# A change to a kernel

A Trainium2 kernel in raw Bass. Each change is traced through the code before it is run; then its result is given, and at the end why.

## The inputs

From the reference program:

~~~python
D_MODEL = 1024
BATCH = 1
SEQ = 256
DEPTH = 2
GRID_W = 64
CTX_LEN = 256
HEAD_DIM = 64
N_SLOTS = D_MODEL // HEAD_DIM
CONV_CH = D_MODEL // 2
CONV_W = 3
NA_HEADS = N_SLOTS // 2
NA_ROWS = 8
NA_COLS = 16
SWA_HEADS = N_SLOTS // 2
SWA_KV_HEADS = max(1, SWA_HEADS // 4)
SWA_WINDOW = 128
BLOCK = 128
DIFF_HEADS = N_SLOTS // 4
D_FF = 256 * math.ceil(8 * D_MODEL / 3 / 256)
N_EXPERTS = 8
TOP_K = 2
D_FF_EXPERT = D_FF // 2
ROPE_THETA = 10000.0
EPS = 1e-6
NEG = -1e30
N_EVEN = (DEPTH + 1) // 2
N_ODD = DEPTH // 2
NA_W = NA_HEADS * HEAD_DIM
EV_Q = 3 * CONV_CH + NA_W
EV_KV = 2 * NA_W
EV_OUT = CONV_CH + NA_W
C_Q = SWA_HEADS * HEAD_DIM
C_KV = SWA_KV_HEADS * HEAD_DIM
D_QK = DIFF_HEADS * 2 * HEAD_DIM
D_V = DIFF_HEADS * 2 * HEAD_DIM
OD_Q = C_Q + D_QK
OD_KV = 2 * C_KV + D_QK + D_V
OD_OUT = C_Q + D_V
DEPTH_2 = 1
A_HEAD_DIM = 64
A_HEADS_PER_GROUP = 4
A_GROUPS = ((128, 1), (512, 4), (2048, 16))
A_HEADS = A_HEADS_PER_GROUP * len(A_GROUPS)
B_HEADS = 8
B_NOPE = 64
def setup_inputs(seed=0):
    out = dict(first_inputs(seed))
    for name, value in second_inputs(seed + 1).items():
        if name != "x":
            out[name + "_2"] = value
    return out
def setup_inputs(seed=0):
    import zlib
    import numpy as np
    out = dict(_drawn_inputs(seed))
    spreads = {}
    factors = {'ev_q_g': 8.0,
     'ev_k_g': 8.0,
     'ev_rpb': 8.0,
     'od_cq_g': 8.0,
     'od_ck_g': 8.0,
     'od_sink': 8.0,
     'od_dq_g': 8.0,
     'od_dk_g': 5.448,
     'od_lam_q1': 3.032,
     'od_lam_k2': 5.406,
     'b_gate_2': 8.0,
     'mla_q_norm_2': 3.251,
     'od_subln_g': 3.112}
    for name, (base, spread) in spreads.items():
        noise = np.random.default_rng([zlib.crc32(name.encode()), seed]).standard_normal(out[name].shape)
        drawn = base * np.exp(spread * noise) if base else spread * noise
        out[name] = jnp.asarray(drawn.astype(out[name].dtype))
    for name, factor in factors.items():
        out[name] = (out[name] * factor).astype(out[name].dtype)
    return out
~~~

## The kernel

This version passes the check below. Parts that the changes do not touch are left out, as marked.

~~~python
import math
from contextlib import ExitStack
import numpy as np
import concourse.bass as bass
from concourse import mybir
F32 = mybir.dt.float32
R32 = mybir.dt.float32r
U32 = mybir.dt.uint32
I32 = mybir.dt.int32
ALU = mybir.AluOpType
ACT = mybir.ActivationFunctionType
AX = mybir.AxisListType
D = 1024
# ... lines 14 to 16 left out
KT = D // 128
(IDN, SEL, ROPC, ROPS, RAC, RAS, RMC, RMS, COLM, IOT, REV, NCORE) = (
    0, 128, 384, 448, 512, 528, 544, 576, 608, 672, 680, 808)
IOTS, UPPER, ONES, NMOE = 0, 128, 256, 384
SWAM, DILM, NCONST = NCORE + NMOE, NCORE + NMOE + 512, NCORE + NMOE + 2048
# ... lines 22 to 58 left out
    col = np.arange(64)
    c0 = np.clip(col - 8, 0, 48)
# ... lines 61 to 81 left out
class Queue:
# ... lines 83 to 85 left out
    def __call__(self, fn, *waits, dma=None):
        t = Tok(self.name)
        self.cur.append((self.wanted(waits), fn, t, dma))
# ... lines 89 to 91 left out
    def wanted(self, waits):
        ws, todo = [], list(waits)
# ... lines 94 to 116 left out
    def last(self):
        return self.done
    def number(self, sem):
        n = 0
        for _, _, t, dma in walk(self.items):
# ... lines 122 to 124 left out
    def emit(self, eng, flag, items=None, seen=None):
        seen = {} if seen is None else seen
        for x in self.items if items is None else items:
# ... lines 128 to 130 left out
            if isinstance(x, Branch):
                steps = {}
                for _, _, t, dma in walk(x.items):
                    sm, v, by = (dma[0], dma[1], 16) if dma else (t.sem, t.val, 1)
# ... lines 135 to 160 left out
        self.items, self.waits = [], waits
# ... lines 162 to 167 left out
class Slot:
    def __init__(self, ap, sem=None):
        self.ap, self.sem, self.n, self._free, self.held = ap, sem, 0, [], False
    @property
    def free(self):
        return self._free
    @free.setter
    def free(self, toks):
        self._free, self.held = toks, False
class Ring:
    def __init__(self, slots):
        self.slots, self.at = slots, 0
    def take(self, hold=True):
        s = self.slots[self.at % len(self.slots)]
        self.at += 1
        assert not (hold and s.held)
        s.held = hold
        return s
# ... lines 186 to 189 left out
def _build(nc, ctx, I, cst_d, scr_d, out_d, stage):
    def sb(name, cols, dt=F32):
        return ctx.enter_context(nc.sbuf_tensor(name, [128, cols], dt))
    def sem(name):
        return ctx.enter_context(nc.semaphore(name))
    pe, act, dve, pool, sp = (Queue(n) for n in ("pe", "act", "dve", "pool", "sp"))
    engines = {"pe": pe, "act": act, "dve": dve, "pool": pool, "sp": sp}
    def dma(q, out, in_, s, count, *waits):
        q(lambda e: e.dma_start(out, in_).then_inc(s, 16), *waits, dma=(s, count))
        d = Tok("dma")
        d.sem, d.val = s, count
        return d
    def fence():
        return [q.last() for q in (pe, act, dve, pool)]
    open_phases = []
    def finish(flag=None):
        while open_phases:
            open_phases[-1].close()
        return _finish(nc, ctx, engines, h_t, hready, out_d, s_out, dma, sem, flag)
    cst = sb("cst", NCORE)
    ident = cst[:, IDN:IDN + 128]
    H = sb("H", 4 * D)
# ... lines 212 to 218 stand in the diff
    GBC = sb("GBC", 2048)
    SM = sb("SM", 320)
    EXPO = sb("EXPO", 2)
    growring = Ring([Slot(ctx.enter_context(nc.sbuf_tensor(f"GROW{i}", [5, 512], F32)), sem(f"s_grow{i}")) for i in range(2)])
    PS = [Slot(ctx.enter_context(nc.psum_tensor(f"ps{i}", [128, 512], F32))) for i in range(8)]
# ... lines 224 to 227 left out
    ring8 = Ring(PS)
# ... lines 229 to 233 left out
    s_bias = sem("s_bias")
# ... lines 235 to 237 left out
    class Phase:
        count = 0
        def __init__(self):
            self.stack = ExitStack()
            open_phases.append(self)
            Phase.count += 1
            self.name = f"ph{Phase.count}_"
            self.n = 0
        def __call__(self, cols, dt=F32, parts=128):
            self.n += 1
            return self.stack.enter_context(nc.sbuf_tensor(f"{self.name}{self.n}", [parts, cols], dt))[:, :]
        def pair(self, cols):
            return self(cols, R32), self(cols, R32)
        def slots(self, n, cols, dt=F32):
            return Ring([Slot(self(cols, dt)) for _ in range(n)])
# ... lines 253 to 272 stand in the diff
        return x.rearrange("p (k n) -> p k n", k=k)
    ahead = []
    def wload(src, k, n):
        s, p = rawring.take(), pairring.take()
# ... lines 277 to 279 left out
        t = dma(sp, v3(raw, k), src.rearrange("(k p) n -> p k n", p=128), s.sem, s.n, s.free)
        free = list(p.free)
# ... lines 282 to 285 left out
        s.free = [a, d]
# ... lines 287 to 289 left out
    def parts(src, dst, *waits):
        hi, lo = dst
        a = act(lambda e: e.activation(hi, src, ACT.Copy), *waits)
        d = dve(lambda e: e.tensor_tensor(lo, src, hi.bitcast(F32), ALU.subtract), a, *waits)
        return [a, d]
    def sub(x, *idx):
        return tuple(y[idx] for y in x)
    def mm3(out, L, R, start, stop, *waits):
# ... lines 298 to 301 left out
    def mm(out, lhsT, rhs, start, stop, *waits):
        return pe(lambda e: e.matmul(out, lhsT, rhs, start=start, stop=stop), *waits)
# ... lines 304 to 308 left out
    def ts(q, out, a, s1, op0, s2, op1, *waits):
        if op1 is None:
            return q(lambda e: e.tensor_scalar(out, a, s1, None, op0), *waits)
        return q(lambda e: e.tensor_scalar(out, a, s1, s2, op0, op1), *waits)
    def stt(out, a, s, b, op0, op1, *waits):
        return dve(lambda e: e.scalar_tensor_tensor(out=out, in0=a, scalar=s, in1=b, op0=op0, op1=op1), *waits)
    def af(out, in_, func, *waits, bias=None, scale=None, accum=None):
        kw = {}
        if bias is not None:
            kw["bias"] = bias
        if scale is not None:
            kw["scale"] = scale
        if accum is not None:
            kw["accum_out"] = accum
        return act(lambda e: e.activation(out, in_, func, **kw), *waits)
    def copy(q, out, in_, *waits):
        if q is act:
            return af(out, in_, ACT.Copy, *waits)
        return q(lambda e: e.tensor_copy(out, in_), *waits)
    turn = [0]
# ... lines 329 to 334 stand in the diff
    def load(q, out, in_, s, cell):
        cell[0] += 16
        return dma(q, out, in_, s, cell[0])
# ... lines 338 to 341 left out
    at = 0
    vec_loads = []
    for name, src, n in (
        ("c", I["c"][0], 8), ("cc", I["c_ctx"], 8), ("n1a", I["norm1_g"][0], 8), ("n1b", I["norm1_g"][1], 8),
        ("n2a", I["norm2_g"][0], 8), ("n2b", I["norm2_g"][1], 8), ("mixpre", I["norm_mix_pre_2"], 8),
        ("mlppre", I["norm_mlp_pre_2"], 8), ("conv", I["ev_conv_w"][0].rearrange("a b -> (a b)"), 12),
        ("qn", I["mla_q_norm_2"], 4), ("kvn", I["mla_kv_norm_2"], 2), ("sub", I["od_subln_g"][0], 1),
    ):
# ... lines 350 to 359 left out
    for n, (o, i_) in enumerate(vec_loads):
# ... lines 361 to 371 left out
    b0.free = [t_vt]
    sg = af(SM[:, 24:40], VT[:, 0:16], ACT.Silu, t_vt)
    t_st = parts(SM[:, 24:40].rearrange("p (v k) -> p k v", v=2), (STQ[:, :, 0:2], STQ[:, :, 2:4]), sg)
    def col(name, k=0):
        return VT[:, rows[name] + k:rows[name] + k + 1]
    modring = Ring(PS[5:6])
    def modulation(l, part, dst, banks, nv=2, rows=False, free=None):
        out, st = {}, {}
        def product(half, kh):
            at = part * D + half * 512
            w, tw, s = wload(I["ada_w"][l, kh * 512:kh * 512 + 512, at:at + 512], 4, 512)
            if kh == 0:
                st["b"] = modring.take()
                g = st["g"] = growring.take()
                g.n += 16
                st["bias"] = dma(pool, g.ap[4:5, :], I["ada_b"][l:l + 1, at:at + 512], g.sem, g.n, list(g.free))
            b = st["b"]
            for k in range(4):
                for i in range(2):
                    t = mm(b.ap[0:4, :], STQ[:, kh * 4 + k, :], w[i][:, k, :], kh + k + i == 0,
                           kh + k + i == 5, tw, t_st, b.free)
            s.free = [t]
            if kh == 1:
                g = st["g"]
                r = copy(dve, g.ap[0:4, :], b.ap[0:4, :], t, list(g.free))
                b.free = [r]
                st[half] = (g, [r, st["bias"]])
        def spread(half):
            g, ready = st[half]
# ... lines 401 to 420 left out
        return [lambda: product(0, 0), lambda: product(0, 1), third, lambda: product(1, 1), lambda: spread(1)], out
    SS = SM[:, 40:72]
    nss = [0]
# ... lines 424 to 442 stand in the diff
            b = ring6.take()
            for k in range(k0, k0 + 2):
                for t in range(2):
# ... lines 446 to 459 stand in the diff
            res.append(e)
# ... lines 461 to 467 stand in the diff
        return ((lambda k: sc[:, 2 * k + v:2 * k + v + 1]), (lambda k: sh[:, 2 * k + v:2 * k + v + 1]), [t] + tok)
    def head_norm(src, nh, hd, dst, ready, ss, sq, *waits):
        w = nh * hd
        a = af(sq[:, 0:w], src, ACT.Square, ready, *waits)
# ... lines 472 to 474 left out
        t2 = tt(dve, dst.rearrange("p (h d) -> p h d", d=hd), src.rearrange("p (h d) -> p h d", d=hd),
                ss[:, 0:nh].rearrange("p (h o) -> p h o", o=1).broadcast_to([128, nh, hd]), ALU.mult, r, *waits)
        return t2
    def attention(units, P, PT, after, filler=()):
        filler = list(filler)
        n = len(units)
        ps, pts = Ring([Slot(p) for p in P]), Ring([Slot(p) for p in PT])
        per = -(-len(filler) // max(n, 1)) if filler else 0
        def scores(u):
            u["P"] = []
            for i, (qs, keys) in enumerate(u["qk"]):
                b = ring5.take()
# ... lines 487 to 493 stand in the diff
                tot = at
                at = 0
                for kap, kn, mask in keys:
                    if mask is not None and not u.get("skew"):
# ... lines 498 to 547 left out
    def residual(dst, ps, g, tmp, *waits):
        t = tt(dve, tmp, ps, g, ALU.mult, *waits)
        t2 = tt(pool, dst, dst, tmp, ALU.add, t, *waits)
        return t, t2
    def proj(x, nt, K, src, n, ready, banks, last=True):
        bs = [banks.take() for _ in range(nt)]
        kc = 2048 // n
        for k0 in range(0, K, kc):
            m = min(kc, K - k0)
# ... lines 557 to 566 stand in the diff
    def feat(x, src, f0, m, ntok, ready, banks):
        w, tw, s = wload(src[:, f0 * 128:(f0 + m) * 128], KT, m * 128)
        per = 512 // ntok
        res = []
        for j in range(m):
            if j % per == 0:
                b = banks.take()
            o = (j % per) * ntok
            for k in range(KT):
                p = mm3(b.ap[:, o:o + ntok], sub(w, slice(None), k, slice(j * 128, (j + 1) * 128)),
                        sub(x, slice(None), k, slice(0, ntok)), k == 0, k == KT - 1, tw, ready, b.free)
            if j % per == per - 1 or j == m - 1:
                res.append((b, p))
        s.free = [p]
        return res
    hready = [t_h] * 4
    def out_proj(w_src, yT, yready, nt, gate, gtok, tmps, tmpfree):
        ends = [None] * nt
        for half in range(2):
            for t, (b, p) in enumerate(proj(yT, nt, KT, w_src[:, half * 512:half * 512 + 512], 512, yready, ring6)):
                tm = tmps[(half * nt + t) % len(tmps)]
                g = gate[:, (t // 2) * D + half * 512:(t // 2) * D + half * 512 + 512]
                t1, t2 = residual(h_t[t][:, half * 512:half * 512 + 512], b.ap[:, :], g, tm.ap, p, gtok, tm.free,
                                  tmpfree, hready[t])
                b.free = [t1]
                tm.free = [t2]
# ... lines 593 to 622 stand in the diff
    for i in range(2):
        for rr in range(2):
            for h in range(8):
# ... lines 626 to 642 stand in the diff
    def turn_all():
        while turns:
            turns.pop(0)()
    def turn_qk(which, t, xq, n_):
# ... lines 647 to 664 stand in the diff
            xq, ss, sq = xqr.take(), ssn.take(), sqr.take()
            n_ = head_norm(b.ap[:, :], 8, 64, xq.ap, p, ss.ap, sq.ap, xq.free, ss.free, sq.free, f0)
            b.free = [n_]
            ss.free = [n_]
# ... lines 669 to 685 stand in the diff
            bu.free = [e2]
            cv3 = CV.rearrange("p (s t) -> p s t", s=2)
            e3 = ts(dve, cv3, CU3[:, :, 0:256], VT[:, rows["conv"] + j:rows["conv"] + j + 1], ALU.mult, None, None,
# ... lines 689 to 697 left out
    f1 = fence()
    LA.close()
    LB = Phase()
    YNT = v3(LB.pair(2048), 4)
    P = [LB(512) for _ in range(4)]
# ... lines 703 to 708 stand in the diff
    fill = st_g1 + st_a + st_b
    NEGM, DEN = SM[:, 144:176], SM[:, 176:208]
    units = []
    y_ready = []
    def finish_tile(bank, den, tok, nh, hd, yslot, dstT, at, *waits):
# ... lines 714 to 717 left out
        bank.free = [e]
        return to_T(yslot, e, nh * hd // 128, dstT, at, *waits)
    def to_T(yslot, e, nchunk, dst, at, *waits):
# ... lines 721 to 723 left out
        yslot.free = [t]
        src = b.ap[:, 0:nchunk * 128].rearrange("p (c t) -> p c t", c=nchunk)
        r = parts(src, sub(dst, slice(None), slice(0, nchunk), slice(at, at + 128)), t, *waits)
        b.free = r
        return r
    for t in range(4):
        ob = oring.take(False)
# ... lines 731 to 743 stand in the diff
                if h == 7:
                    y_ready.append(finish_tile(ob, DEN[:, t * 8:t * 8 + 8], tok, 8, 64, yn_slots[t % 2],
                                               YNT, t * 128, f1))
            units.append(dict(skew=True, qk=[(q, keys)], v=v, o=ob.ap[:, h * 64:(h + 1) * 64], neg=[NEGM[:, n_:n_ + 1]],
                              den=[DEN[:, n_:n_ + 1]], pre=[qk_done, t_bm], done=done,
                              ofree=(lambda ob=ob, h=h: ob.free if h == 0 else None)))
    attention(units, P, PTb, f1, fill)
# ... lines 751 to 756 stand in the diff
    dep = [r_sh2["t"], r_sc2["t"]]
    f3 = fence()
    LB.close()
    L0.close()
    LF = Phase()
    AT4 = v3(LF.pair(4096), KT)
    LX = Phase()
    XS, TM = LX.slots(2, 1024), LX.slots(3, 512)
    gr = [mod_group("n2a", sh2, sc2, v, dep) for v in range(2)]
    a_ready = norm_T(h_t[0:2], hready[0:2], XS, TM, gr[0], AT4, 0, f3) + \
        norm_T(h_t[2:4], hready[2:4], XS, TM, gr[1], AT4, 256, f3)
    f4 = fence()
    LX.close()
    HID = v3(LF.pair(11 * 512), 11)
# ... lines 771 to 777 stand in the diff
    st3, r_sh2 = modulation(1, 3, sh2b, ring7)
    st4, r_sc2 = modulation(1, 4, sc2b, ring7)
    fill += st + st2 + st3 + st4
# ... lines 781 to 783 left out
    for blk in range(2):
        hid_ready = [None] * 11
        for f0_ in range(0, 11, 2):
# ... lines 787 to 791 left out
            for j in range(m):
                sl, th = SIL.take(), THD.take()
                e1 = af(sl.ap, r1[j][0].ap[:, :], ACT.Silu, r1[j][1], sl.free, f4)
# ... lines 795 to 802 left out
        for half in range(2):
            res = proj([sub(HID, slice(None), k) for k in range(11)], 4, 11,
                       I["ffn_w2"][0, blk * 1408:(blk + 1) * 1408, half * 512:half * 512 + 512], 512, hid_ready, ring7)
            for t, (b, p) in enumerate(res):
                tm = TMPS[t]
# ... lines 808 to 820 left out
    f5 = fence()
# ... lines 822 to 825 left out
    sh1, sc1, sh2, sc2 = sh1b, sc1b, sh2b, sc2b
    f5 = fence()
    LF.close()
# ... lines 829 to 840 stand in the diff
        dma(act, GAIN[:, i * 64:(i + 1) * 64], I[nm].broadcast_to([128, 64]), s_l1, c_l1[0], f5)
    for i, nm in enumerate(("od_lam_q1", "od_lam_k1", "od_lam_q2", "od_lam_k2")):
        c_l1[0] += 16
        dma(act, LV[:, i * 64:(i + 1) * 64], I[nm].broadcast_to([128, 64]), s_l1, c_l1[0], f5)
# ... lines 845 to 847 left out
    dma(act, SNK, I["od_sink"].broadcast_to([128, 8]), s_l1, c_l1[0], f5)
    c_l1[0] += 16
    t_l1 = dma(act, MSK, cst_d[:, SWAM:SWAM + 512], s_l1, c_l1[0], f5)
    LX = Phase()
# ... lines 852 to 859 stand in the diff
    sinv = cst[:, ROPS:ROPS + 64].rearrange("p (i q f) -> p i q f", i=2, q=2)
    GN = GAIN.rearrange("p (g q h f) -> p g q h f", g=4, q=2, h=2)
    for g in range(4):
        sc = 0.125 if g in (0, 2) else 1.0
# ... lines 864 to 870 left out
    t = dve(lambda e: e.tensor_reduce(LM[:, 0:2], LP.rearrange("p (a b) -> p a b", a=2), AX.X, ALU.add), t, dve.last())
    t = af(LM[:, 2:4], LM[:, 0:2], ACT.Exp, t, f5)
    t = tt(dve, LM[:, 4:5], LM[:, 2:3], LM[:, 3:4], ALU.subtract, t)
    t_lam = ts(dve, LM[:, 4:5], LM[:, 4:5], LAM_INIT, ALU.add, None, None, t)
# ... lines 875 to 883 stand in the diff
    SQ = Ring([Slot(A3(512)) for _ in range(2)])
    qk_done = []
    def rope(x, g, i, nh, dst, tmp, ready, *waits):
# ... lines 887 to 889 left out
        a = tt(dve, dst.rearrange("p (h f) -> p h f", h=nh), x.rearrange("p (h f) -> p h f", h=nh), tc, ALU.mult,
               ready, t_tab, *waits)
        for r_ in range(2):
            tsv = TS5[:, g, i, :, r_, :].rearrange("p (o q) f -> p o q f", o=1).broadcast_to([128, nh, 2, 16])
            b = tt(pool, t4[:, :, :, r_, :], x4[:, :, :, 1 - r_, :], tsv, ALU.mult, ready, t_tab, *waits)
        return tt(dve, dst, dst, tmp, ALU.add, a, b)
    def qkv_unit(b, at, w, g, t, p, dst3, dup):
        nh = w // 64
        xn, xr, xt, sq, ss = XN.take(), XR.take(), XT.take(), SQ.take(), ssn.take()
        n_ = head_norm(b.ap[:, at:at + w], nh, 64, xn.ap[:, 0:w], p, ss.ap, sq.ap, xn.free, ss.free, sq.free, f6)
        ss.free = sq.free = [n_]
# ... lines 901 to 908 left out
        xn.free = [r]
        nc_ = w // 128
        if dup:
# ... lines 912 to 915 left out
            nc_ = nh
        src = xr.ap[:, 128:384] if dup else xr.ap
        def later():
            b2 = ring8.take()
# ... lines 920 to 928 stand in the diff
    for c0, w_, kind in ((0, 512, "cq"), (512, 512, "dq"), (1024, 256, "ckv"), (1280, 512, "dk"), (1792, 512, "dv")):
        res = proj(AT4, 2 if kind in ("cq", "dq") else 4, KT, I["od_w_in"][0, :, c0:c0 + w_], w_, a_ready, ring8)
# ... lines 931 to 949 left out
    P = [XN.slots[0].ap, XN.slots[1].ap, XR.slots[0].ap, XR.slots[1].ap, XR.slots[3].ap, TC, TS]
# ... lines 951 to 955 left out
    for t in range(2):
        ob = oring.take(False)
# ... lines 958 to 966 stand in the diff
                if h == 7:
                    r = slice(t * 8, t * 8 + 8)
                    a = tt(dve, RD[:, r], SNK, NEGM[:, r], ALU.add, tok)
# ... lines 970 to 977 left out
    for t in range(2):
        ob = oring.take(False)
        for h in range(4):
# ... lines 981 to 987 stand in the diff
                if h == 3:
                    ys = yn_slots[t % 2]
                    ss, sq = ssn.take(), dslots[0]
# ... lines 991 to 996 left out
            units.append(dict(qk=qk, v=v, o=ob.ap[:, h * 128:(h + 1) * 128],
                              neg=[NEGM[:, n_:n_ + 1], NEGM[:, n_ + 1:n_ + 2]],
                              den=[DEN[:, n_:n_ + 1], DEN[:, n_ + 1:n_ + 2]], dd=DEN[:, n_:n_ + 2],
                              rd=RD[:, n_:n_ + 2], lam=LM[:, 4:5], diff=True, pre=[qk_done, t_lam, t_sub], done=done,
# ... lines 1001 to 1007 stand in the diff
    f9 = fence()
    A3.close()
    M = Phase()
    XSP = [M.pair(1024) for _ in range(2)]
    CM = M(NMOE)
    GATE, SELM, RANK = M(16), M(16), M(16)
    RW = M(64).rearrange("p (k e) -> p k e", k=KT)
    LG, MX, IX = M(16), M(16), M(16)
    IXu, FLG = M(16, U32), M(2, I32)
    MACC = [M(1024) for _ in range(2)]
# ... lines 1018 to 1020 left out
    LX = Phase()
    XS = LX.slots(2, 1024)
    XT32 = LX(2048).rearrange("p (k t) -> p k t", k=KT)
    dep = [r_sh2["t"], r_sc2["t"]]
    sc_, sh_, gt = mod_group("n2b", sh2, sc2, 0, dep)
    x_ready = []
    for t in range(2):
        ss = SS[:, t:t + 1]
# ... lines 1029 to 1033 left out
    a_ready = []
    for k0 in range(0, KT, 2):
# ... lines 1036 to 1043 left out
        b.free = [e]
# ... lines 1045 to 1051 left out
    b.free = [e]
    iot = cst[:, IOT:IOT + 8]
    gate_t = []
    for t in range(2):
# ... lines 1056 to 1070 left out
        b2 = stt(SELM[:, r], iot, IX[:, t * 8 + 1:t * 8 + 2], SELM[:, r], ALU.is_equal, ALU.add, b1)
# ... lines 1072 to 1083 left out
    b.free = [t_rank, m]
    f10 = fence()
    LX.close()
    PM = [v3(M(1024, R32), 8) for _ in range(2)]
    XG = v3(M.pair(1024), KT)
    TMG = M.slots(2, 512)
    SIL, HD = M.slots(2, 512), M.slots(2, 512)
# ... lines 1091 to 1097 stand in the diff
    onehot = {}
    def make_onehot(base, free):
        for ex in range(8):
            for t in range(2):
                c = t * 8 + ex
                src = CM[:, IOTS:IOTS + 128]
# ... lines 1104 to 1112 left out
    def gather(ex):
        b = ring8.take()
        for t in range(2):
            p = tr(b.ap[:, t * 128:(t + 1) * 128], PM[t][:, ex, :].bitcast(F32), onehot[ex, t], b.free)
        pt = ptr.take()
        e = copy(act, pt.ap, b.ap[:, 0:256], p, pt.free, f10)
        b.free = [e]
        toks = []
        for kb in range(2):
            b = ring8.take()
            for j in range(4):
                k = kb * 4 + j
                for t in range(2):
                    for i in (1, 0):
                        p = mm(b.ap[:, j * 128:(j + 1) * 128], XSP[t][i][:, k * 128:(k + 1) * 128], PM[t][:, ex, :],
                               t == 0 and i == 1, t == 1 and i == 0, b.free, x_ready, onehot[ex, t])
            tm = TMG.take()
            for j in range(4):
                k = kb * 4 + j
                o_, i_ = tm.ap[:, j * 128:(j + 1) * 128], b.ap[:, j * 128:(j + 1) * 128]
                if kb == 0:
                    a = ts(dve, o_, i_, sc_(k), ALU.mult, sh_(k), ALU.add, p, gt, tm.free, f10)
                else:
                    a = af(o_, i_, ACT.Identity, p, gt, tm.free, f10, scale=sc_(k), bias=sh_(k))
            b.free = [a]
            w_ = parts(v3(tm.ap, 4), sub(XG, slice(None), slice(kb * 4, kb * 4 + 4)), a, XGf)
            tm.free = w_
            toks.append(w_)
        return pt, e, toks
    def hidden(ex, f0_, fw, ready):
        b1, b3 = ring8.take(), ring8.take()
        for k0 in (0, 4):
# ... lines 1145 to 1153 left out
        e1 = af(sl.ap[:, 0:fw], b1.ap[:, 0:fw], ACT.Silu, p1, sl.free, f10)
        b1.free = [e1]
        e2 = tt(dve, hd.ap[:, 0:fw], sl.ap[:, 0:fw], b3.ap[:, 0:fw], ALU.mult, e1, p, hd.free, f10)
        b3.free = [e2]
        sl.free = [e2]
# ... lines 1159 to 1164 left out
        hd.free = [p]
        r = parts(b.ap[:, 0:fw].rearrange("p (k n) -> p k n", k=n),
                  sub(HT, slice(None), slice(f0_ // 128, f0_ // 128 + n)), p, HTf)
        b.free = r
        return r
    def scatter(ex, pt, pte, yr):
        for t in range(2):
            for half in range(2):
# ... lines 1173 to 1176 left out
                dst = MACC[t][:, hs]
# ... lines 1178 to 1184 left out
        pt.free = [p]
        YPf[:] = [p]
    CH = ((0, 512), (512, 512), (1024, 384))
    def experts():
        nxt = gather(0)
        late = None
        for ex in range(8):
            pt, pte, ready = nxt
            hs_ = [hidden(ex, *CH[0], ready)]
            if late:
                scatter(*late)
            hs_.append(hidden(ex, *CH[1], ready))
            rd = [turn_hidden(hs_[0][0], hs_[0][1], *CH[0])]
# ... lines 1198 to 1203 stand in the diff
                w, tw, s_ = wload(I["moe_w2"][0, ex, k0 * 128:(k0 + m_) * 128, :], m_, 1024)
                for k in range(k0, k0 + m_):
                    for half in range(2):
                        p = mm3(yb[half].ap[:, :], sub(HT, slice(None), k),
                                sub(w, slice(None), k - k0, slice(half * 512, half * 512 + 512)), k == 0, k == 10, tw,
                                rd, yb[half].free)
# ... lines 1210 to 1217 stand in the diff
                r = parts(yb[half].ap[:, :], sub(YP, slice(None), slice(half * 512, half * 512 + 512)), p, YPf)
                yb[half].free = r
                yr.append(r)
# ... lines 1221 to 1236 left out
        hready[t] = tt(dve, h_t[t], h_t[t], MACC[t], ALU.add, a, hready[t])
    f11 = fence()
# ... lines 1239 to 1242 left out
    S = Phase()
# ... lines 1244 to 1247 left out
    GA = [S(2048) for _ in range(2)]
    QA = v3(S(6 * 256), 6)
    KA = v3(S(6 * 256), 6)
    VA = v3(S(2 * 768), 2)
    QCT = v3(S.pair(4 * 256), 4)
    KCT = v3(S.pair(2 * 256), 2)
    KPE = S(64)
# ... lines 1255 to 1260 stand in the diff
    XS, TM = LX.slots(2, 1024), LX.slots(3, 512)
    a_ready = norm_T(h_t[0:2], hready[0:2], XS, TM, ((lambda k: col("mixpre", k)), None, [t_vt]), AT2, 0, f11)
    f12 = fence()
    LX.close()
    qk_done = []
    for n in range(6):
        res = proj(AT2, 2, KT, I["w_in_2"][:, n * 384:(n + 1) * 384], 384, a_ready, ring8)
        turn_all()
        for t, (b, p) in enumerate(res):
# ... lines 1270 to 1275 left out
            sc = 0.125 if n < 2 else 1.0
# ... lines 1277 to 1302 left out
    for c0, w_, wr, nm, dst in ((2304, 512, 512, "qn", QCT), (2816, 288, 256, "kvn", KCT)):
# ... lines 1304 to 1340 left out
        rt.free = [r]
# ... lines 1342 to 1356 left out
    SC = Phase()
    MSK = SC(1536)
    P = [SC(256) for _ in range(4)]
    PTb = [SC(256) for _ in range(2)]
    YA = [Slot(SC(256)) for _ in range(2)]
    QM, KM = v3(SC(2048), 8), v3(SC(2048), 8)
# ... lines 1363 to 1462 left out
        rt.free = rtb.free = [r]
        kpe = KPE[:, t * 32:(t + 1) * 32].rearrange("p (o f) -> p o f", o=1).broadcast_to([128, 8, 32])
        kr = copy(pool, k4[:, :, 64:96], kpe, t_kpe[t], f14, kfree)
        for x_, dst, dep_ in ((x4, QM, [r]), (k4, KM, [es, kr])):
# ... lines 1467 to 1500 left out
    for nm, x, k_, rdy, off in (("w_o_a_2", OAT, 2, ya_ready, 0), ("w_o_b_2", OBT, 4, yb_ready, 1024)):
# ... lines 1502 to 1512 left out
    for t in range(2):
        for kb in range(2):
            b = ring8.take()
            for j in range(4):
                k = kb * 4 + j
                tp = tr(b.ap[:, j * 128:(j + 1) * 128], GA[t][:, k * 128:(k + 1) * 128], e1s[t, kb], b.free)
# ... lines 1519 to 1522 left out
    def post_norm(ybufs, yready, gain, gtok, junk):
        res = []
        a = None
        for t in range(2):
            ss = SS[:, t:t + 1]
# ... lines 1528 to 1537 left out
    for half in range(2):
        for t, (b, p) in enumerate(proj(mixT, 2, KT, I["w_out_2"][:, half * 512:half * 512 + 512], 512, m_ready, ring8)):
            e = copy(either(), YO[t][:, half * 512:half * 512 + 512], b.ap[:, :], p, f17)
            b.free = [e]
            yr[t].append(e)
# ... lines 1543 to 1548 stand in the diff
    S.close()
    T = Phase()
    PG2 = T(1024)
# ... lines 1552 to 1554 left out
    LX = Phase()
    XS, TM = LX.slots(2, 1024), LX.slots(3, 512)
    a_ready = norm_T(h_t[0:2], hready[0:2], XS, TM, ((lambda k: col("mlppre", k)), None, [t_vt]), AT2, 0, f18)
    f19 = fence()
# ... lines 1559 to 1565 stand in the diff
    for f0_ in range(0, 32, 2):
        for b, p in feat(AT2, I["w_ff1_2"], f0_, 2, 256, a_ready, ring4):
            r, q = RL.take(), RL.take()
# ... lines 1569 to 1576 left out
    for k0 in range(0, 32, 2):
        w, tw, s = wload(I["w_ff2_2"][k0 * 128:(k0 + 2) * 128, :], 2, 1024)
# ... lines 1579 to 1588 left out
        s.free = [p]
    hready[0:2] = post_norm(YO, yr, PG2, t_pg, JK)
    return finish(FLG[0:1, 0:1])
def _finish(nc, ctx, engines, h_t, hready, out_d, s_out, dma, sem, flag):
    sp = engines["sp"]
    for t in range(2):
        last = dma(sp, out_d[0, t * 128:(t + 1) * 128, :], h_t[t], s_out, 16 * (t + 1), hready[t])
# ... lines 1596 to 1615 left out
def kernel(**inputs):
# ... lines 1617 to 1628 left out
    out_d = nc.dram_tensor("out_0", (1, 256, D), F32, kind="ExternalOutput").ap()
# ... lines 1630 to 1633 left out
~~~

## The check

Each version is built for the chip and then run in the instruction-level simulator with its race detector on. The run must end, and the outputs must be finite and agree with the reference within bounds. A version can fail by a data race, a semaphore race, a deadlock, NaN or inf, wrong values, a read of memory that it has not written, or a refusal by the build. The simulator fills memory that was never written with NaN and refuses most reads of bytes that still belong to an earlier tile.

## Change 1, to the kernel above

~~~diff
--- before.py
+++ after.py
@@ -212,7 +212,7 @@
     h_t = [H[:, t * D:(t + 1) * D] for t in range(4)]
     rawring = Ring([Slot(sb(f"raw{i}", 2048), sem(f"s_raw{i}")) for i in range(2)])
     more_raws = [Slot(None, sem(f"s_more{i}")) for i in range(3)]
-    pairring = Ring([Slot((sb(f"whi{i}", 2048, R32), sb(f"wlo{i}", 2048, R32))) for i in range(3)])
+    pairring = Ring([Slot((sb(f"whi{i}", 2048, R32), sb(f"wlo{i}", 2048, R32))) for i in range(2)])
     VT = sb("VT", 256)
     MODT = sb("MODT", 128)
     STQ = sb("STQ", 32, R32)[:, :].rearrange("p (k v) -> p k v", v=4)
@@ -253,20 +253,20 @@
         def close(self):
             open_phases.remove(self)
             self.stack.close()
-    def more_slots(phase, n, m, free):
-        for x in more_raws[:n]:
-            x.ap = phase(2048)
+    def more_slots(raws, pairs, free):
+        for x, ap in zip(more_raws, raws):
+            x.ap = ap
             x.free = list(free)
             rawring.slots.append(x)
-        for _ in range(m):
-            x = Slot(phase.pair(2048))
+        for ap in pairs:
+            x = Slot(ap)
             x.free = list(free)
             pairring.slots.append(x)
         del ahead[:]
     def fewer_slots():
         del rawring.slots[2:]
-        del pairring.slots[3:]
-        del ahead[3 - 1:]
+        del pairring.slots[2:]
+        del ahead[:]
     def v3(x, k):
         if isinstance(x, tuple):
             return tuple(v3(y, k) for y in x)
@@ -329,6 +329,22 @@
     def either():
         turn[0] += 1
         return act if turn[0] % 2 else dve
+    L0 = Phase()
+    QT3, KT3 = v3(L0.pair(2048), 4), v3(L0.pair(2048), 4)
+    V = L0(2048)
+    YC = v3(L0.pair(2048), 4)
+    BREV = (L0(2048), L0(2048))
+    LA = Phase()
+    AT4f = LA.pair(4096)
+    AT4 = v3(AT4f, KT)
+    XS = LA.slots(2, 1024)
+    TM = LA.slots(3, 512)
+    GC = LA(1024)
+    CUB = LA(516)
+    RP = GC[:, 0:128]
+    more_slots(BREV, [tuple(x[:, i * 2048:(i + 1) * 2048] for x in AT4f) for i in range(2)], [])
+    lent = rawring.slots[2:]
+    z_rp = pool(lambda e: e.memset(RP, 0.0))
     P0 = Phase()
     VR = P0(256)
     small = 0
@@ -424,19 +440,20 @@
     def rstd(ss, n, w, *waits):
         t = ts(dve, ss, ss, 1.0 / w, ALU.mult, EPS, ALU.add, *waits)
         return tt(pool, ss, ss, EXPO[:, 0:1].broadcast_to([128, n]) if n > 1 else EXPO[:, 0:1], ALU.pow, t, z_e)
-    def norm_T(tiles, ready, xs, tmps, group, out, col0, *waits):
+    def norm_x(tiles, ready, slots, at, *waits):
         toks = []
-        for t in range(2):
-            ss = SS[:, t:t + 1]
-            x = xs.take()
-            a = af(x.ap, tiles[t], ACT.Square, ready[t], *waits, x.free, ssf[t], accum=ss)
+        for t, x in enumerate(slots):
+            ss, f = SS[:, at + t:at + t + 1], ssf[at + t]
+            a = af(x.ap, tiles[t], ACT.Square, ready[t], *waits, x.free, list(f), accum=ss)
             r = rstd(ss, 1, D, a)
-            if t:
+            if t % 2:
                 r = af(x.ap, tiles[t], ACT.Copy, r, scale=ss)
             else:
                 r = ts(dve, x.ap, tiles[t], ss, ALU.mult, None, None, r)
-            ssf[t] = [r]
+            f[:] = [r]
             toks.append((x, r))
+        return toks
+    def norm_turn(toks, tmps, group, out, col0, *waits):
         res = []
         sc, sh, gt = group
         for k0 in range(0, KT, 2):
@@ -446,14 +463,19 @@
                     o = (k - k0) * 256 + t * 128
                     p = tr(b.ap[:, o:o + 128], toks[t][0].ap[:, k * 128:(k + 1) * 128], toks[t][1], b.free)
             tm = tmps.take()
+            free = list(tm.free)
             fr = []
             for k in range(k0, k0 + 2):
                 i_ = b.ap[:, (k - k0) * 256:(k - k0) * 256 + 256]
                 o_ = tm.ap[:, (k - k0) * 256:(k - k0) * 256 + 256]
-                if sh is None:
-                    fr.append(ts(dve, o_, i_, sc(k), ALU.mult, None, None, p, gt, tm.free, *waits))
+                if k0 % 4:
+                    kw = {} if sh is None else {"bias": sh(k)}
+                    fr.append(af(o_, i_, ACT.Copy if sh is None else ACT.Identity, p, gt, free, *waits, scale=sc(k),
+                                 **kw))
+                elif sh is None:
+                    fr.append(ts(dve, o_, i_, sc(k), ALU.mult, None, None, p, gt, free, *waits))
                 else:
-                    fr.append(ts(dve, o_, i_, sc(k), ALU.mult, sh(k), ALU.add, p, gt, tm.free, *waits))
+                    fr.append(ts(dve, o_, i_, sc(k), ALU.mult, sh(k), ALU.add, p, gt, free, *waits))
             b.free = [fr[-1]]
             e = parts(v3(tm.ap, 2), sub(out, slice(None), slice(k0, k0 + 2), slice(col0, col0 + 256)), fr, *waits)
             tm.free = e
@@ -461,7 +483,10 @@
         for t in range(2):
             toks[t][0].free = [p]
         return res
-    ssf = [[], []]
+    def norm_T(tiles, ready, xs, tmps, group, out, col0, *waits):
+        return norm_turn(norm_x(tiles, ready, [xs.take() for _ in range(2)], 0, *waits), tmps, group, out, col0,
+                         *waits)
+    ssf = [[] for _ in range(4)]
     def mod_group(name, sh, sc, v, tok):
         s3 = sc.rearrange("p (k v) -> p k v", v=2)[:, :, v]
         t = stt(s3, s3, 1.0, VT[:, rows[name]:rows[name] + 8], ALU.add, ALU.mult, tok, t_vt)
@@ -487,7 +512,8 @@
                 at = 0
                 for kap, kn, mask in keys:
                     by_pe = mask is not None and u.get("skew")
-                    s = mm(b.ap[:, at:at + kn], qs, kap, True, not by_pe, u["pre"], b.free)
+                    product = mm3 if isinstance(kap, tuple) else mm
+                    s = product(b.ap[:, at:at + kn], qs, kap, True, not by_pe, u["pre"], b.free)
                     if by_pe:
                         s = mm(b.ap[:, at:at + kn], cst[:, REV:REV + 128], mask, False, True, u["pre"])
                     at += kn
@@ -557,10 +583,11 @@
             w, tw, s = wload(src[k0 * 128:(k0 + m) * 128, :], m, n)
             ends = []
             for t in range(nt):
+                rdy = ready[t // 2] if isinstance(ready, dict) else ready
                 for k in range(k0, k0 + m):
                     xk = x[k] if isinstance(x, list) else sub(x, slice(None), k)
                     p = mm3(bs[t].ap[:, 0:n], sub(xk, slice(None), slice(t * 128, (t + 1) * 128)),
-                            sub(w, slice(None), k - k0), k == 0, last and k == K - 1, tw, ready, bs[t].free)
+                            sub(w, slice(None), k - k0), k == 0, last and k == K - 1, tw, rdy, bs[t].free)
                 ends.append(p)
             s.free = [p]
         return list(zip(bs, ends))
@@ -593,30 +620,14 @@
                 ends[t] = t2
         for t in range(nt):
             hready[t] = ends[t]
+    xns = norm_x(h_t, hready, [Slot(V[:, i * 1024:(i + 1) * 1024]) for i in range(2)] + XS.slots, 0)
     sh1, sc1, sh2, sc2, sh1b, sc1b, sh2b, sc2b = (MODT[:, i * 16:(i + 1) * 16] for i in range(8))
     st, r_sh1 = modulation(0, 0, sh1, ring5)
     st2, r_sc1 = modulation(0, 1, sc1, ring5)
     for f in st + st2:
         f()
-    fz = fence()
+    fewer_slots()
     P0.close()
-    L0 = Phase()
-    QT, KTT, V = L0(2048), L0(2048), L0(2048)
-    YC = v3(L0.pair(2048), 4)
-    BREV = (L0(2048), L0(2048))
-    LA = Phase()
-    AT4 = v3(LA.pair(4096), KT)
-    XS = LA.slots(2, 1024)
-    TM = LA.slots(3, 512)
-    GC = LA(1024)
-    CUB = LA(516)
-    RP = GC[:, 0:128]
-    dep = [r_sh1["t"], r_sc1["t"]]
-    g0 = mod_group("n1a", sh1, sc1, 0, dep)
-    g1 = mod_group("n1a", sh1, sc1, 1, dep)
-    a_ready = norm_T(h_t[0:2], hready[0:2], XS, TM, g0, AT4, 0, fz) + \
-        norm_T(h_t[2:4], hready[2:4], XS, TM, g1, AT4, 256, fz)
-    z_rp = pool(lambda e: e.memset(RP, 0.0), fz)
     t_rp = dma(pool, RP[0:120, 48:79], I["ev_rpb"][0].rearrange("h r c -> (h r) c"), s_scr, 16, z_rp)
     t_sc = dma(pool, scr_d[:, :], RP[0:120, :], s_scr, 32, t_rp)
     nb = 0
@@ -626,17 +637,22 @@
                 src = bass.AP(tensor=scr_d.tensor, offset=(h * 15 + 7 - 2 * i - rr) * 128,
                               ap=[[1, 64], [128, 4], [1, 64]])
                 nb += 16
-                t_bias = dma(pool, BREV[i][rr * 64:rr * 64 + 64, h * 256:h * 256 + 256]
-                             .rearrange("p (j c) -> p j c", j=4), src, s_bias, nb, t_sc, fz)
+                t_bias = dma(sp, BREV[i][rr * 64:rr * 64 + 64, h * 256:h * 256 + 256]
+                             .rearrange("p (j c) -> p j c", j=4), src, s_bias, nb, t_sc, lent[i].free)
     for i in range(2):
         bv = BREV[i].rearrange("p (g c) -> p g c", c=64)
         t_bm = tt(pool, bv, bv, cst[:, COLM:COLM + 64].rearrange("p (o c) -> p o c", o=1).broadcast_to([128, 32, 64]),
                   ALU.add, t_bias, t_cst, *([t_bm] if i else []))
-    f0 = fence()
+    z_cu = pool(lambda e: e.memset(CUB, 0.0))
+    dep = [r_sh1["t"], r_sc1["t"]]
+    g0 = mod_group("n1a", sh1, sc1, 0, dep)
+    g1 = mod_group("n1a", sh1, sc1, 1, dep)
+    a_ready = {0: norm_turn(xns[0:2], TM, g0, AT4, 0), 1: norm_turn(xns[2:4], TM, g1, AT4, 256)}
+    a_all = [a_ready[0], a_ready[1]]
+    f0 = [q.last() for q in (pe, act, dve)]
     xqr = Ring([Slot(x.ap[:, i * 512:(i + 1) * 512]) for x in XS.slots for i in range(2)])
     sqr = Ring([Slot(TM.slots[i].ap) for i in range(2)])
     ssn = Ring([Slot(SM[:, 80 + 8 * i:88 + 8 * i]) for i in range(8)])
-    QT3, KT3 = (x.rearrange("p (c t) -> p c t", c=4) for x in (QT, KTT))
     V3 = V.rearrange("p (t f) -> p t f", t=4)
     qk_done = []
     turns = []
@@ -647,18 +663,18 @@
         b2 = ring8.take()
         for c in range(4):
             tp = tr(b2.ap[:, c * 128:(c + 1) * 128], xq.ap[:, c * 128:(c + 1) * 128], n_, b2.free)
-        xq.free = [tp]
-        dst = (QT3, KT3)[which][:, :, t * 128:(t + 1) * 128]
-        src = b2.ap[:, :].rearrange("p (c t) -> p c t", c=4)
-        e = ts(dve, dst, src, col(("ev_q_g", "ev_k_g")[which]), ALU.mult, 0.125 if which == 0 else 1.0, ALU.mult, tp)
+        dst = sub((QT3, KT3)[which], slice(None), slice(None), slice(t * 128, (t + 1) * 128))
+        e = ts(dve, xq.ap, b2.ap[:, :], col(("ev_q_g", "ev_k_g")[which]), ALU.mult, 0.125 if which == 0 else 1.0,
+               ALU.mult, tp)
         b2.free = [e]
+        e = xq.free = parts(v3(xq.ap, 4), dst, e)
         qk_done.append(e)
     for which in range(3):
         res = proj(AT4, 4, KT, I["ev_w_in"][0, :, 1536 + which * 512:2048 + which * 512], 512, a_ready, ring8)
         turn_all()
         for t, (b, p) in enumerate(res):
             if which == 2:
-                e = copy(either(), V3[:, t, :], b.ap[:, :], p, fz)
+                e = copy(either(), V3[:, t, :], b.ap[:, :], p, f0)
                 b.free = [e]
                 qk_done.append(e)
                 continue
@@ -669,17 +685,16 @@
             sq.free = [n_]
             turns.append(lambda which=which, t=t, xq=xq, n_=n_: turn_qk(which, t, xq, n_))
     conv_done = []
-    z_cu = pool(lambda e: e.memset(CUB, 0.0), f0)
     CU3 = CUB.rearrange("p (s t) -> p s t", s=2)
     cvfree = [list(x.free) for x in sqr.slots] + [[]]
     gcf = [[], []]
     for jj in range(2):
-        ps = [feat(AT4, I["ev_w_in"][0, :, c0:c0 + 512], 2 * jj, 2, 512, a_ready, ring8) for c0 in (512, 1024, 0)]
+        ps = [feat(AT4, I["ev_w_in"][0, :, c0:c0 + 512], 2 * jj, 2, 512, a_all, ring8) for c0 in (512, 1024, 0)]
         for j in (2 * jj, 2 * jj + 1):
             (bc, pc), (bu, pu), (bg, pg) = (x[j % 2] for x in ps)
             g = GC[:, (j % 2) * 512:(j % 2 + 1) * 512]
             CV = TM.slots[j % 3].ap
-            e1 = copy(act, g, bc.ap[:, :], pc, f0, gcf[j % 2])
+            e1 = copy(act, g, bc.ap[:, :], pc, f0, t_sc, gcf[j % 2])
             bc.free = [e1]
             e2 = tt(dve, CU3[:, :, 1:257], g.rearrange("p (s t) -> p s t", s=2),
                     bu.ap[:, :].rearrange("p (s t) -> p s t", s=2), ALU.mult, e1, pu, z_cu, gcf)
@@ -703,6 +718,7 @@
     PTb = [LB(512) for _ in range(2)]
     yn_slots = [Slot(LB(512)) for _ in range(2)]
     TMPS = [Slot(LB(512)) for _ in range(4)]
+    more_slots([LB(2048)], [], f1)
     st_g1, r_g1 = modulation(0, 2, GBC, ring5, rows=True)
     st_a, r_sh2 = modulation(0, 3, sh2, ring5)
     st_b, r_sc2 = modulation(0, 4, sc2, ring5)
@@ -731,13 +747,14 @@
         ofree = list(ob.free)
         for h in range(8):
             c, o = h // 2, (h % 2) * 64
-            q = QT3[o:o + 64, c, t * 128:(t + 1) * 128]
+            rows_ = slice(o, o + 64)
+            q = sub(QT3, rows_, c, slice(t * 128, (t + 1) * 128))
             if t < 2:
-                keys = [(KT3[o:o + 64, c, 0:256], 256, BREV[t][:, h * 256:h * 256 + 256]),
-                        (KT3[o:o + 64, c, 256:512], 256, None)]
+                keys = [(sub(KT3, rows_, c, slice(0, 256)), 256, BREV[t][:, h * 256:h * 256 + 256]),
+                        (sub(KT3, rows_, c, slice(256, 512)), 256, None)]
                 v = [V3[:, j, h * 64:(h + 1) * 64] for j in range(4)]
             else:
-                keys = [(KT3[o:o + 64, c, 256:512], 256, None)]
+                keys = [(sub(KT3, rows_, c, slice(256, 512)), 256, None)]
                 v = [V3[:, j, h * 64:(h + 1) * 64] for j in (2, 3)]
             n_ = t * 8 + h
             def done(tok, t=t, h=h, ob=ob):
@@ -751,6 +768,7 @@
     f2 = fence()
     out_proj(I["ev_w_out"][0], [sub(YC, slice(None), k) for k in range(4)] + [sub(YNT, slice(None), k) for k in range(4)],
              [conv_done, y_ready], 4, GBC, [r_g1["t"]], TMPS, f2)
+    fewer_slots()
     f3 = fence()
     if stage == 1:
         return finish()
@@ -771,7 +789,7 @@
     SIL, THD = LF.slots(3, 512), LF.slots(3, 512)
     TMPS = [Slot(LF(512)) for _ in range(4)]
     hfree = f4
-    more_slots(LF, 1, 0, f4)
+    more_slots([LF(2048)], [LF.pair(2048)], f4)
     fill, r_g2 = modulation(0, 5, GBC, ring7, rows=True, free=f3)
     st, r_sh1 = modulation(1, 0, sh1b, ring7)
     st2, r_sc1 = modulation(1, 1, sc1b, ring7)
@@ -829,12 +847,12 @@
     A3 = Phase()
     MSK, GAIN, LV, SNK, SUBG = A3(512), A3(256), A3(256), A3(8), A3(128)
     TC, TS, LM, LP = A3(4 * 128), A3(4 * 128), A3(8), A3(128)
-    CQT, DQT, DKT = A3(1024), A3(1024), A3(2048)
-    CKT = A3(1024)
+    CQ3, DQ3, DK3, CK3 = (v3(A3.pair(n), k) for n, k in ((1024, 4), (1024, 4), (2048, 4), (1024, 2)))
     CV = A3(4 * 128).rearrange("p (t f) -> p t f", t=4)
     DV = A3(2048).rearrange("p (t f) -> p t f", t=4)
-    YT = v3(A3.pair(2048), KT)
-    AT4 = v3(A3.pair(4096), KT)
+    AT4f = A3.pair(4096)
+    AT4 = v3(AT4f, KT)
+    YT = v3(tuple(x[:, 0:2048] for x in AT4f), KT)
     c_l1 = [0]
     for i, nm in enumerate(("od_cq_g", "od_ck_g", "od_dq_g", "od_dk_g")):
         c_l1[0] += 16
@@ -852,8 +870,8 @@
     XS, TM = LX.slots(2, 1024), LX.slots(3, 512)
     dep = [r_sh1["t"], r_sc1["t"]]
     gr = [mod_group("n1b", sh1, sc1, v, dep) for v in range(2)]
-    a_ready = norm_T(h_t[0:2], hready[0:2], XS, TM, gr[0], AT4, 0, f5) + \
-        norm_T(h_t[2:4], hready[2:4], XS, TM, gr[1], AT4, 256, f5)
+    a_ready = {0: norm_T(h_t[0:2], hready[0:2], XS, TM, gr[0], AT4, 0, f5),
+               1: norm_T(h_t[2:4], hready[2:4], XS, TM, gr[1], AT4, 256, f5)}
     TC5 = TC.rearrange("p (g i q h f) -> p g i q h f", g=4, i=2, q=2, h=2)
     TS5 = TS.rearrange("p (g i q h f) -> p g i q h f", g=4, i=2, q=2, h=2)
     cosv = cst[:, ROPC:ROPC + 64].rearrange("p (i q f) -> p i q f", i=2, q=2)
@@ -875,9 +893,6 @@
     t_sub = ts(dve, SUBG, SUBG, 1.0 - LAM_INIT, ALU.mult, None, None, t_l1)
     f6 = fence()
     LX.close()
-    CQ3, DQ3 = (x.rearrange("p (c t) -> p c t", c=4) for x in (CQT, DQT))
-    DK3 = DKT.rearrange("p (c t) -> p c t", c=4)
-    CK3 = CKT.rearrange("p (c t) -> p c t", c=2)
     XN = Ring([Slot(A3(512)) for _ in range(2)])
     XR = Ring([Slot(A3(512)) for _ in range(4)])
     XT = Ring([Slot(A3(512)) for _ in range(2)])
@@ -920,9 +935,9 @@
             for c in range(nc_):
                 tp = tr(b2.ap[:, c * 128:(c + 1) * 128], src[:, c * 128:(c + 1) * 128], r, b2.free)
             xr.free = [tp]
-            e = copy(either(), dst3[:, 0:nc_, t * 128:(t + 1) * 128],
-                     b2.ap[:, 0:nc_ * 128].rearrange("p (c t) -> p c t", c=nc_), tp, f6)
-            b2.free = [e]
+            e = parts(v3(b2.ap[:, 0:nc_ * 128], nc_),
+                      sub(dst3, slice(None), slice(0, nc_), slice(t * 128, (t + 1) * 128)), tp, f6)
+            b2.free = e
             qk_done.append(e)
         turns.append(later)
         return n_
@@ -958,9 +973,10 @@
         for h in range(8):
             o = (h % 2) * 64
             kv = h // 4
-            q = CQ3[o:o + 64, h // 2, t * 128:(t + 1) * 128]
-            keys = [(CK3[o:o + 64, kv, 0:256], 256, MSK[:, t * 256:t * 256 + 256]),
-                    (CK3[o:o + 64, kv, 256:512], 256, None)]
+            rows_ = slice(o, o + 64)
+            q = sub(CQ3, rows_, h // 2, slice(t * 128, (t + 1) * 128))
+            keys = [(sub(CK3, rows_, kv, slice(0, 256)), 256, MSK[:, t * 256:t * 256 + 256]),
+                    (sub(CK3, rows_, kv, slice(256, 512)), 256, None)]
             v = [CV[:, j, kv * 64:(kv + 1) * 64] for j in range(4)]
             n_ = t * 8 + h
             def done(tok, t=t, h=h, ob=ob):
@@ -981,7 +997,8 @@
             qk = []
             for i in range(2):
                 o = i * 64
-                qk.append((DQ3[o:o + 64, h, t * 128:(t + 1) * 128], [(DK3[o:o + 64, h, 0:512], 512, None)]))
+                qk.append((sub(DQ3, slice(o, o + 64), h, slice(t * 128, (t + 1) * 128)),
+                           [(sub(DK3, slice(o, o + 64), h, slice(0, 512)), 512, None)]))
             v = [DV[:, j, h * 128:(h + 1) * 128] for j in range(4)]
             n_ = 16 + t * 8 + h * 2
             def done(tok, t=t, h=h, ob=ob):
@@ -1001,7 +1018,7 @@
                               ofree=(lambda ob=ob, h=h: ob.free if h == 0 else None)))
     attention(units, P, PTb, f7, fill)
     f8 = fence()
-    TMPS = [Slot(CQT[:, i * 512:(i + 1) * 512]) for i in range(2)] + [Slot(DQT[:, i * 512:(i + 1) * 512]) for i in range(2)]
+    TMPS = [Slot(x) for x in P[:4]]
     out_proj(I["od_w_out"][0], YT, y_ready, 2, G1BC, [r_g1["t"]], TMPS, f8)
     if stage == 3:
         return finish()
@@ -1091,7 +1108,7 @@
     HT = v3(M.pair(1408), 11)
     PT = [Slot(M(256, R32)) for _ in range(2)]
     YP = M.pair(1024)
-    more_slots(M, 3, 0, f10)
+    more_slots([M(2048) for _ in range(3)], [M.pair(2048)], f10)
     XGf, HTf, YPf = [f10], [f10], [f10]
     ptr = Ring(PT)
     macc = [[None, None], [None, None]]
@@ -1198,6 +1215,8 @@
             hs_.append(hidden(ex, *CH[2], ready))
             XGf[:] = [hs_[2][2]]
             rd.append(turn_hidden(hs_[1][0], hs_[1][1], *CH[1]))
+            if ex < 7:
+                nxt = gather(ex + 1)
             yb = [ring8.take() for _ in range(2)]
             for k0 in range(0, 11, 2):
                 m_ = min(2, 11 - k0)
@@ -1210,8 +1229,6 @@
                 s_.free = [p]
                 if k0 == 0:
                     rd.append(turn_hidden(hs_[2][0], hs_[2][1], *CH[2]))
-                if k0 == 4 and ex < 7:
-                    nxt = gather(ex + 1)
             HTf[:] = [p]
             yr = []
             for half in range(2):
@@ -1255,6 +1272,7 @@
     XR = S.slots(3, 512)
     RT = S.slots(2, 384)
     SQ = S.slots(2, 512)
+    more_slots([], [S.pair(2048)], f11)
     SA = Phase()
     AT2 = v3(SA.pair(2048), KT)
     LX = Phase()
@@ -1543,6 +1561,7 @@
     hready[0:2] = post_norm(YO, yr, PG, t_b2, JUNK)
     if stage == 5:
         return finish(FLG[0:1, 0:1])
+    fewer_slots()
     f18 = fence()
     SD.close()
     SB.close()
@@ -1559,7 +1578,7 @@
     LX.close()
     HID = v3(T.pair(32 * 256), 32)
     RL = T.slots(2, 512)
-    more_slots(T, 1, 0, f19)
+    more_slots([T(2048)], [T.pair(2048)], f19)
     YO = [T(1024) for _ in range(2)]
     JK = T(1024)
     hid_ready = []
~~~

### Trace

1. Hunks in order.
- `pairring` 3 to 2 global pairs; `more_slots`/`fewer_slots` take given buffers and cut back to 2.
- L0 and LA open before P0; BREV lent as raw slots, AT4f as two pairs; `z_rp` early.
- `norm_T` split into `norm_x`/`norm_turn`; alternate chunks on ScalarE; `ssf` has four entries.
- `attention` picks `mm3` for tuple keys; `proj` takes a dict of readiness.
- Early `norm_x` into V and XS; `fz` removed; bias DMAs move to sp; `f0` loses pool.
- Q/K become float32r pairs (QT3, KT3, CQ3, DQ3, DK3, CK3); YT aliases AT4f; TMPS become `P[:4]`.
- Slots added in LB, LF, M, S, T; `fewer_slots()` added after `out_proj` and before `f18`; `gather(ex + 1)` moves up.

2. Space at the new peak (globals + L0 + LA + P0), in 4-byte columns. Globals: 808 + 4096 + 4096 (raws) + 8192 (pairs) + 256 + 128 + 32 + 2048 + 320 + 2 + 1024 (GROW) = 21002. L0: 4096 + 4096 + 2048 + 4096 + 4096 = 18432. LA: 8192 + 2048 + 1536 + 1024 + 516 = 13316. VR: 256. Sum 53006 columns = 212024 bytes. The Trainium skill's SBUF page gives about 208 KiB usable, roughly 212,800 bytes, so about 800 bytes remain. Padding of EXPO and small tiles costs tens of bytes. Any other P0 tile stands in lines left out, so this stays a small risk rather than a finding.

3. Other phases. LB: 4096 + 2048 + 1024 + 1024 + 2048 + 2048 = 12288; with L0 and globals 51722. LF: 8192 + 11264 + 3072 + 2048 + 2048 + 4096 = 30720, again 51722. M, S and T each receive the 4096 columns that the globals lost. A3 gains 5120 for pairs, loses 4096 for YT, and the globals lost 4096. No growth to fear there.

4. Can loans into AT4f meet `norm_turn`'s writes? The two modulations make eight `wload` calls over four raws and four pairs. `parts(... out ...)` waits on `fr`, which waits on `gt`; `gt` holds `dep = [r_sh1["t"], r_sc1["t"]]`, which follow every product. The transposes `p` also come later on PE, and the TensorE page says matmuls complete in program order. The old weights have been read before AT4 is overwritten.

5. Can BREV be overwritten while it is a raw buffer? `lent = rawring.slots[2:]` keeps the Slot objects after `fewer_slots`. Each bias DMA waits `t_sc, lent[i].free`, the last conversions `[a, d]` of that slot, which themselves waited on the load. `nb` runs 16, 32, ..., 512 for 2·2·8 = 32 DMAs, and the only waited value is 512, the full sum, so DMA completion order does not matter. The slot object is rebound in LB after that point in the build, and `s.n` continues counting.

6. Could sp wedge on `t_sc`? `t_sc` needs pool to pass `z_rp`, the pows of `norm_x`, the modulation bias DMAs and `t_rp`. The bias DMAs need growring slots freed by `spread`, after products whose loads stand earlier on sp. No cycle arises.

7. First `norm_x`: slots are V[0:1024], V[1024:2048], XS0 and XS1; ss columns are SS 0 to 3; `ready` is `[t_h]*4`. Square writes each x, `rstd` waits, then tile 0 and 2 scale on VectorE, 1 and 3 on ScalarE. `norm_turn(xns[2:4])` indexes `toks[0..1]` into columns 256 to 511. Buffers are fresh, so empty `free` lists are sufficient.

8. Reuse after it. V3 copies now wait `f0`, whose pe entry follows the transposes that read V. XS halves (`xqr`) and TM (`sqr`) are rewritten by `head_norm` with `f0`. TM slot 2 has `cvfree` empty, but `e1` waits `f0` and `e2` waits `e1` on the chain leading to CV. Is pool's absence from `f0` harmful? Pool's work there is the pow on SS, RP, BREV and CUB: `t_bm` stands in `pre`, `z_cu` in `e2`, and `e1` waits `t_sc`, closing the RP/GC overlap.

9. P0 closes without a fence. The next allocation after it is LB, after LA closes at `f1`; `VR` was consumed before `t_vt`, which the modulations wait on. LB's raw slot has `free = list(f1)`.

10. `norm_turn` by chunk: k0 = 0 and 4 on VectorE, 2 and 6 on ScalarE. `ACT.Copy` with an AP scale is already used in `norm_x`, and `Identity` with AP scale and bias in `gather`. `free = list(tm.free)` holds both earlier readers. `b.free = [fr[-1]]` names the later of two operations on one engine.

11. `turn_qk`: `ts` overwrites xq.ap after `tp`, the last of four transposes; `parts` then reads it as [128,4,128] into QT3/KT3 and becomes `xq.free`. hi goes through ScalarE, lo through VectorE after it. The list in `qk_done` nests like `y_ready`'s lists. Layer 1's `later` does the same from PSUM; since `d` waits `a`, the two engines do not share the bank at once.

12. Scores: t=0, h=1: rows 64:128, K = 64. Key 0 fills columns 0:256 with `mm3(..., True, False)`, the mask matmul closes it, then key 1 starts in 256:512. The PSUM page says `first_mm` clears the whole bank's bits, but key 0's sum is finished by then. The later calls with QA/KA and QM/KM pass plain APs and take `mm`. `mm3`'s body is left out; `proj` uses it with the same flags.

13. Dict readiness: `proj` maps t = 0,1 to entry 0 and 2,3 to entry 1, matching columns 0:256 and 256:512; `feat` gets `a_all`. Layer 1's printed use is `proj`.

14. YT over AT4f: YT is written by `parts` after PE transposes which follow all projections on PE, so AT4's readers are complete. `P[:4]` are 512 wide and `f8` precedes their use as TMPS.

15. `gather(ex + 1)` early: `XGf[:] = [hs_[2][2]]` precedes it; the older `pt` was freed by `scatter(*late)`; three ring8 banks are taken and freed before `yb`. Reading banks is in step with two `yb` banks held afterwards.

16. Two pairs suffice where one weight is held at a time (`proj`, `feat`, modulation, `hidden`); `hidden` has three. S's pair waits `f11` and is dropped before S closes.

17. The riskiest access is the overwriting of lent AT4f and BREV; `gt` and `lent[i].free` close it. What remains is the margin of about 800 bytes. The forecast is a pass.

Verdict before the run: it passes the check (chance of passing: 80 in 100).

### Result

The version passed the check.

## Why change 1 passed

A near version failed with a data race:

~~~text
PsumBankConflict: PSUM bank conflict (core 0): Activation READ(ps1) and the earlier DVE READ(ps1) both use PSUM bank 1, partitions 0-31, and nothing orders them: the earlier instruction is DVE instruction #29 and engine Activation is only synchronized with DVE instructions through #27.
[cut]
~~~

From that version to this one:

~~~diff
--- before.py
+++ after.py
@@ -469,5 +469,5 @@
                 i_ = b.ap[:, (k - k0) * 256:(k - k0) * 256 + 256]
                 o_ = tm.ap[:, (k - k0) * 256:(k - k0) * 256 + 256]
-                if k % 2:
+                if k0 % 4:
                     kw = {} if sh is None else {"bias": sh(k)}
                     fr.append(af(o_, i_, ACT.Copy if sh is None else ACT.Identity, p, gt, free, *waits, scale=sc(k),
@@ -477,5 +477,5 @@
                 else:
                     fr.append(ts(dve, o_, i_, sc(k), ALU.mult, sh(k), ALU.add, p, gt, free, *waits))
-            b.free = fr
+            b.free = [fr[-1]]
             e = parts(v3(tm.ap, 2), sub(out, slice(None), slice(k0, k0 + 2), slice(col0, col0 + 256)), fr, *waits)
             tm.free = e
~~~

The easiest break is two engines reading one PSUM bank in `norm_turn`. Each `k0` takes one bank with `b = ring6.take()`, and two scale operations, `k0` and `k0 + 1`, then read it. Both wait for the same transpose token `p`, and neither waits for the other.

The line that keeps this right is `if k0 % 4:`. For `k0` = 0, 2, 4, 6 it gives VectorE, ScalarE, VectorE, ScalarE, so both reads of a bank stand on one engine. ScalarE and VectorE queues are strict FIFO (Trainium skill, PSUM page), so `b.free = [fr[-1]]`, the later read, is enough before the bank is refilled.

The near version chose by `k % 2`: `k0` on VectorE and `k0 + 1` on ScalarE, on the same bank. Its message names Activation READ(ps1) against DVE instruction #29, with Activation synchronized only through #27. The pair is likely the first chunk's two scale operations. `b.free = fr` ordered both against the next writer but not against each other.

The rule comes from the message and the PSUM page: two engines on one bank and quadrant collide, reads against reads included. The conversion in `parts` reads `tm.ap`, not the bank.

On a chip. No chip run of this version is shown, and a pass in the simulator leaves that open.

The trace in hindsight. The forecast was right. Step 10 decided the point only in part: "by chunk: k0 = 0 and 4 on VectorE, 2 and 6 on ScalarE" and "two operations on one engine" are the facts that hold, but it never asked whether two engines read one bank. Step 11 asked that question only of `parts`, and step 17 named the lent buffers as the riskiest access instead.

The sums recount: 53006 columns, 212024 bytes, about 800 left under about 212,800.

Step 2 left open any other P0 tile, and the build settles that the kernel fits. Steps 4 (`spread`), 9 (the use of VR) and 12 (the body of `mm3`) rested partly on left-out lines.

To carry over. When work on a PSUM bank is split between ScalarE and VectorE, check that the split falls between banks or quadrants, or that one engine's read waits for the other's, since two unordered reads of one bank and quadrant already conflict.
